# A change to a kernel

A Trainium2 kernel in raw Bass. Each change is traced through the code before it is run; then its result is given, and at the end why.

## The inputs

From the reference program:

~~~python
D_MODEL = 1024
BATCH = 1
SEQ = 128
DEPTH = 2
DEC_BATCH = 1
DEC_SEQ = 1024
PAST_LEN = 128
GRID_W = 64
MLA_HEADS = 6
MLA_Q_RANK = 384
MLA_KV_RANK = 256
MLA_NOPE_DIM = 64
MLA_ROPE_DIM = 32
MLA_V_DIM = 64
MLA_QK_DIM = MLA_NOPE_DIM + MLA_ROPE_DIM
MLA_WIDTH = MLA_HEADS * MLA_V_DIM
FNET_GROUPS = 4
FNET_GROUP_DIM = 64
FNET_WIDTH = FNET_GROUPS * FNET_GROUP_DIM
GQA_HEADS = 6
GQA_KV_HEADS = 2
GQA_HEAD_DIM = 64
GQA_GROUP = GQA_HEADS // GQA_KV_HEADS
GQA_WIDTH = GQA_HEADS * GQA_HEAD_DIM
MIX_WIDTH = MLA_WIDTH + FNET_WIDTH + GQA_WIDTH
IN_SIZES = (MLA_Q_RANK, MLA_KV_RANK, MLA_ROPE_DIM, FNET_WIDTH,
            GQA_WIDTH, GQA_KV_HEADS * GQA_HEAD_DIM, GQA_KV_HEADS * GQA_HEAD_DIM)
IN_WIDTH = sum(IN_SIZES)
D_FF = -(-8 * D_MODEL // (3 * 256)) * 256
ROPE_THETA = 10000.0
EPS = 1e-6
Q_BLOCK = 128
kernel_name = "hybrid_mla_fnet_gqa_diffusion_step"
~~~

The reference program's inputs, by name, type and shape:

~~~text
x_prompt: float32 [1, 128, 1024]
x_sample: float32 [1, 1024, 1024]
cache_mla_ckv: float32 [1, 2, 128, 256]
cache_mla_krope: float32 [1, 2, 128, 32]
cache_gqa_k: float32 [1, 2, 128, 2, 64]
cache_gqa_v: float32 [1, 2, 128, 2, 64]
c: float32 [1, 1024]
c_ctx: float32 [1024]
w_ada: float32 [2, 1024, 6144]
b_ada: float32 [2, 6144]
g_norm1: float32 [2, 1024]
g_norm2: float32 [2, 1024]
w_in: float32 [2, 1024, 1568]
g_q_a: float32 [2, 384]
w_q_up: float32 [2, 384, 576]
g_kv_a: float32 [2, 256]
w_kv_up: float32 [2, 256, 768]
g_q_head: float32 [2, 64]
g_k_head: float32 [2, 64]
w_out: float32 [2, 1024, 1024]
w_ffn_gate: float32 [2, 1024, 2816]
w_ffn_up: float32 [2, 1024, 2816]
w_ffn_down: float32 [2, 2816, 1024]
g_final: float32 [1024]
~~~

## The kernel

This version passes the check below. Parts that the changes do not touch are left out, as marked.

~~~python
from contextlib import ExitStack
import numpy as np
import concourse.bass as bass
from concourse import mybir
F32 = mybir.dt.float32
F32R = mybir.dt.float32r
ALU = mybir.AluOpType
ACT = mybir.ActivationFunctionType
AX_X = mybir.AxisListType.X
P = 128
D_MODEL, DEPTH, EPS = 1024, 2, 1e-6
CTX, LAT, PAST = 128, 1024, 128
T = CTX + LAT
KEYS = CTX + PAST + LAT
KT = KEYS // P
DK = D_MODEL // P
G, GW = 3, T // 3
NOPE, ROPE, VD, HEADS = 64, 32, 64, 6
# ... lines 19 to 36 left out
RING, STAGES = 6, 3
# ... lines 38 to 70 left out
    total, after = [0] * slots, []
# ... lines 72 to 80 left out
TILES, GROUPS = 18, 10
LAST_OF_GROUP = [9 * h + e for h in range(2) for e in (1, 3, 5, 7, 8)]
PAIRS = HEADS
PREP_AT = (3, 5, 7)
# ... lines 85 to 88 left out
def chunk_no(s, c=0):
    if s < 0:
        return chunk_no(s + TILES, c) - PAIR_CHUNKS
# ... lines 92 to 94 left out
def chunks_through(s):
    return chunk_no(s) + len(chunks_of(s))
PAIR_CHUNKS = 50
def products_at(s, first, last):
    if s - 4 in LAST_OF_GROUP:
        return LAST_OF_GROUP.index(s - 4)
    if not first and s + TILES - 4 in LAST_OF_GROUP:
        return LAST_OF_GROUP.index(s + TILES - 4) - GROUPS
# ... lines 103 to 112 stand in the diff
    ctx = ExitStack()
    with ctx:
# ... lines 115 to 119 left out
        at = [0]
        def place(name, shape, dt, offset):
            return nc.alloc_sbuf_tensor_at(name, shape, dt, offset=base + offset)
        def keep(name, shape, dt=F32):
            size = int(np.prod(shape[1:])) * 4
            size += -size % 32
            at[0] += size
            return place(name, shape, dt, at[0] - size)
        x = keep("x", [P, DK, T])
# ... lines 129 to 138 stand in the diff
        probs = place("probs", [P, 2, T], F32, rs_at)
        act_lo = place("act_lo", [P, 2, T], F32R, rs_at)
        ident = keep("ident", [P, P])
        ones = keep("ones", [P, P])
        head_ones = keep("head_ones", [P, P])
        mod = keep("mod", [P, DEPTH * 48, 2])
        vecs = keep("vecs", [P, 80])
        lmod = keep("lmod", [P, 48, 2])
        b_ada_t = keep("b_ada_t", [P, 96])
        lvec = keep("lvec", [P, 32])
        gs = keep("gs", [P, 2, DK, 2])
        silu_c = keep("silu_c", [P, 2, DK])
# ... lines 151 to 159 left out
        def phase(first, *tensors):
            got, off = [], ph + first
            for name, shape, dt in tensors:
                got.append(place(name, shape, dt, off))
                off += int(np.prod(shape[1:])) * 4
            assert off <= room, (tensors[-1][0], off - room)
            return got
# ... lines 167 to 169 left out
        EVB = EV_SLOTS * GW * 4
        ev_q, u_raw, u_hi, u_lo, a_hi, a_lo, r_raw, r_out = phase(
            0, ("ev_q", [P, EV_SLOTS, GW], F32), ("u_raw", [P, 2, T], F32), ("u_hi", [P, 2, T], F32R),
            ("u_lo", [P, 2, T], F32R), ("a_hi", [P, 9, 512], F32R), ("a_lo", [P, 9, 512], F32R),
            ("r_raw", [P, 2, 4, GW], F32), ("r_out", [P, RO_SLOTS, GW], F32))
        cache_t = place("cache_t", [P, 2, P], F32, rs_at + 3 * GW * 4)
        cq_raw, cq_hi, cq_lo, ckv_hi, ckv_lo, nat_out = phase(
            EVB, ("cq_raw", [P, 3, T], F32), ("cq_hi", [P, 3, T], F32R), ("cq_lo", [P, 3, T], F32R),
            ("ckv_hi", [P, 2, KEYS], F32R), ("ckv_lo", [P, 2, KEYS], F32R), ("nat_out", [P, 416], F32))
        cache_in, ctx_in = phase(EVB, ("cache_in", [P, 416], F32), ("ctx_in", [P, 4, P], F32))
        qst, vst, mq_hi, mq_lo, mk_hi, mk_lo, mv, gq2, gk2, gk_lo, gv2, pt_hi, pt_lo, o_both = phase(
            0, ("qst", [P, T], F32), ("vst", [P, KT, VD], F32), ("mq_hi", [P, T], F32R), ("mq_lo", [P, T], F32R),
            ("mk_hi", [P, KEYS], F32R), ("mk_lo", [P, KEYS], F32R), ("mv", [P, KT, P], F32R),
            ("gq2", [P, T], F32R), ("gk2", [P, KEYS], F32R), ("gk_lo", [P, KEYS], F32R), ("gv2", [P, KT, P], F32R),
# ... lines 184 to 192 stand in the diff
            return nc.dram_tensor(name, shape, F32, kind="Internal").ap()
        s_in = dram("s_in", (SCR_ROWS, T))
# ... lines 195 to 198 left out
        s_kn = dram("s_kn", (HEADS, NOPE, KEYS))
        s_kr = dram("s_kr", (ROPE, KEYS))
        s_gq = dram("s_gq", (HEADS, VD, T))
        s_gk = dram("s_gk", (2, VD, KEYS))
        s_v = dram("s_v", (KEYS, 8, VD))
        s_cc = dram("s_cc", (KVR, CTX))
        s_mix = dram("s_mix", (16, 64, T))
        def sem(name):
            return ctx.enter_context(nc.semaphore(name))
        unit_loaded = [sem(f"unit_loaded{i}") for i in range(STAGES)]
# ... lines 209 to 228 left out
        q_loaded, k_loaded, v_loaded = sem("q_loaded"), sem("k_loaded"), sem("v_loaded")
        prep_hi, prep_q, prep_k, prep_v = sem("prep_hi"), sem("prep_q"), sem("prep_k"), sem("prep_v")
# ... lines 231 to 237 stand in the diff
        gate_mm, up_mm, silu_done, act_f, act_h, act_done = (
            sem("gate_mm"), sem("up_mm"), sem("silu_done"), sem("act_f"), sem("act_h"), sem("act_done"))
        down_mm, down_add = sem("down_mm"), sem("down_add")
        pre_loaded, pre_const, pre_ident, pre_tr, pre_vec, pre_silu, pre_tab = (
            sem("pre_loaded"), sem("pre_const"), sem("pre_ident"), sem("pre_tr"), sem("pre_vec"), sem("pre_silu"),
            sem("pre_tab"))
# ... lines 244 to 250 stand in the diff
        w_in_v = a["w_in"].rearrange("l (k p) n -> l p k n", p=P)
        w_q_up_v = a["w_q_up"].rearrange("l (k p) (h n) -> l k p h n", p=P, h=HEADS)
        w_kv_up_v = a["w_kv_up"].rearrange("l (k p) (h c n) -> l k c p h n", p=P, h=HEADS, c=2)
        w_out_v = a["w_out"].rearrange("l (k p) n -> l p k n", p=P)
# ... lines 255 to 261 stand in the diff
            return slice(g * GW, (g + 1) * GW)
        def key_pieces(g):
            if g == 0:
                return [(0, CTX, 0), (CTX, GW, CTX + PAST)]
            return [(0, GW, g * GW + PAST)]
        def halves(g):
            return [(0, 0, CTX), (1, CTX, GW)] if g == 0 else [(1, g * GW, (g + 1) * GW)]
# ... lines 269 to 287 left out
        def settle(eng):
            eng.sem_inc(settled[eng], 1)
        @block.sync
        def _(sp):
            n = 0
            for src, r0, rn in (("c_ctx", 0, 8), ("c", 8, 8)):
                v = a[src] if src == "c_ctx" else a[src].rearrange("a d -> (a d)")
                sp.dma_start(vec_rows[r0:r0 + rn, :], v.rearrange("(k p) -> k p", p=P)).then_inc(pre_loaded, 16)
            sp.dma_start(vec_rows[16:32, :], a["g_norm1"].rearrange("l (k p) -> (l k) p", p=P)).then_inc(pre_loaded, 16)
            sp.dma_start(vec_rows[32:48, :], a["g_norm2"].rearrange("l (k p) -> (l k) p", p=P)).then_inc(pre_loaded, 16)
            sp.dma_start(vec_rows[48:56, :], a["g_final"].rearrange("(k p) -> k p", p=P)).then_inc(pre_loaded, 16)
            sp.dma_start(vec_rows[56:62, :], a["g_q_a"].rearrange("l (k p) -> (l k) p", p=P)).then_inc(pre_loaded, 16)
            sp.dma_start(vec_rows[62:66, :], a["g_kv_a"].rearrange("l (k p) -> (l k) p", p=P)).then_inc(pre_loaded, 16)
            for j, name in enumerate(("g_q_head", "g_k_head")):
                r0 = 66 + 2 * j
                sp.dma_start(vec_rows[r0:r0 + 2, 0:64], a[name]).then_inc(pre_loaded, 16)
                sp.dma_start(vec_rows[r0:r0 + 2, 64:128], a[name]).then_inc(pre_loaded, 16)
                for q in range(4):
                    sp.dma_start(vec_rows[r0 + 4:r0 + 6, 32 * q:32 * q + 32],
                                 a[name][:, 32 * (1 - q % 2):32 * (1 - q % 2) + 32]).then_inc(pre_loaded, 16)
            sp.dma_start(ada_rows[:, :], a["b_ada"].rearrange("l (k p) -> (l k) p", p=P)).then_inc(pre_loaded, 16)
            sp.dma_start(tab_in[:, 0:256], a["t_chan"]).then_inc(pre_loaded, 16)
            sp.dma_start(tab_in[:, 256:512], a["t_ctx"]).then_inc(pre_loaded, 16)
            for i in range(9):
                if i >= 2:
# ... lines 313 to 320 stand in the diff
                    sp.wait_ge(unit_split, l * UNITS + u + 1)
                    settle(sp)
                    dst = w_in_st[:, s, c0:c1 or unit_width(u)]
                    if dst_shape:
                        dst = dst.rearrange("p (k n) -> p k n", n=dst_shape)
                    sp.dma_start(dst, src).then_inc(unit_loaded[s], 16)
                def wait_ev_stored(jobs):
# ... lines 328 to 330 left out
                    for s, v in sorted(need.items()):
                        sp.wait_ge(ev_stored[s], l * EV_TOTAL[s] + v)
                        settle(sp)
# ... lines 334 to 340 left out
                def load_r(r):
# ... lines 342 to 346 left out
                    def get(dst, src):
                        sp.dma_start(dst, src).then_inc(r_loaded[s], 16)
# ... lines 349 to 390 left out
                for k in range(N_QUP):
                    load_unit(U_QUP + k, w_q_up_v[l, k, :, :, 0:NOPE], NOPE, 0, HEADS * NOPE)
                    sp.dma_start(w_in_st[:, (U_QUP + k) % STAGES, HEADS * NOPE:HEADS * (NOPE + ROPE)]
                                 .rearrange("p (h n) -> p h n", n=ROPE), w_q_up_v[l, k, :, :, NOPE:])\
                        .then_inc(unit_loaded[(U_QUP + k) % STAGES], 16)
# ... lines 396 to 398 left out
                for k in range(N_KVUP):
                    load_unit(U_KVUP + k, w_kv_up_v[l, k, 0], NOPE, 0, HEADS * NOPE)
                    sp.dma_start(w_in_st[:, (U_KVUP + k) % STAGES, HEADS * NOPE:HEADS * (NOPE + VD)]
                                 .rearrange("p (h n) -> p h n", n=VD), w_kv_up_v[l, k, 1])\
                        .then_inc(unit_loaded[(U_KVUP + k) % STAGES], 16)
# ... lines 404 to 454 left out
                def store_o(p, pi, g):
                    sp.wait_ge(o_done, pi * GROUPS + g + 1)
# ... lines 457 to 496 stand in the diff
                        sp.wait_ge(mix_split, l * G * DK + i - 3)
                    sp.dma_start(wk[:, i % 4, :], mix_v[k * P:(k + 1) * P, cols(g)]).then_inc(mix_loaded[i % 4], 16)
                for m in range(STAGES, N_OUT):
                    load_unit(U_OUT + m, w_out_v[l, :, :, m * P:(m + 1) * P], P)
                with sp.Fori(0, CHUNKS) as c:
                    for j in range(6):
                        s = (U_FFN + j) % STAGES
                        sp.wait_ge(unit_split, l * UNITS + c * 6 + U_FFN + j + 1)
                        if j < 4:
                            src = (w_gate_v, w_up_v)[j % 2][l, c, j // 2]
                            dst = w_in_st[:, s, :].rearrange("p (k n) -> p k n", n=P)
                        else:
                            src = w_down_v[l, c, j - 4]
                            dst = w_in_st[:, s, :].rearrange("p (k n) -> p k n", n=512)
                        sp.dma_start(dst, src).then_inc(unit_loaded[s], 16)
            for i in range(9):
                sp.wait_ge(y_ev_act, i + 1)
                sp.wait_ge(y_ev_dve, i + 1)
                dst = o["y_prompt"][0] if i == 0 else o["y_sample"][0, (i - 1) * P:i * P, :]
                sp.dma_start(dst, y_out[:, i % 2, :]).then_inc(y_stored[i % 2], 16)
            sp.wait_ge(y_stored[0], 5 * 16)
            sp.wait_ge(y_stored[1], 4 * 16)
            for s in range(EV_SLOTS):
                sp.wait_ge(ev_stored[s], DEPTH * EV_TOTAL[s])
            sp.wait_ge(nat_stored, DEPTH * 48)
        @block.gpsimd
        def _(pool):
            pool.memset(ident[:, :], 0.0).then_inc(pre_ident, 1)
# ... lines 525 to 527 left out
            with pool.Fori(0, DEPTH) as l:
# ... lines 529 to 539 left out
                def split_unit(u):
                    s, st, w = u % RING, u % STAGES, unit_width(u)
                    pool.wait_ge(unit_loaded[st], l * (STAGE_LOADS[st] * 16) + loads_through(u) * 16)
                    wait_slot_used(u - RING)
# ... lines 544 to 592 left out
                def pair(p, last=False):
                    pi = l * PAIRS + p
                    steps = [low_steps(False, pi * 2 + 1), () if last else low_steps(True, pi * 2 + 2)]
                    for s in range(TILES):
                        pool.wait_ge(inv_done, pi * TILES + s + 1)
                        settle(pool)
                        n = P if is_ctx(s) else T
                        pool.tensor_scalar(probs[:, s % 2, 0:n], probs[:, s % 2, 0:n], exp_inv[:, s:s + 1], 1.0,
                                           ALU.mult, ALU.mult).then_inc(p_done, 1)
# ... lines 602 to 609 stand in the diff
                    pair(p)
# ... lines 611 to 616 stand in the diff
                for u in range(U_FFN + 4, U_FFN + 6):
                    split_unit(u)
                with pool.Fori(1, CHUNKS) as c:
                    for j in range(6):
                        s, st = j, j % STAGES
                        n = l * UNITS + c * 6 + U_FFN + j
                        pool.wait_ge(unit_loaded[st], l * (STAGE_LOADS[st] * 16) + c * (6 // STAGES * 16)
# ... lines 624 to 628 left out
                        settle(pool)
# ... lines 630 to 633 left out
            for i in range(G * DK):
                g, k = divmod(i, DK)
                pool.wait_ge(sq_used, (2 * DEPTH + 1) * G * DK + 4)
                pool.wait_ge(stat_rs, DEPTH * STATS + g + 1)
# ... lines 638 to 641 left out
        def _(act):
# ... lines 643 to 672 left out
            with act.Fori(0, DEPTH) as l:
                act.wait_ge(lay_ready, l + 1)
                norm_x(l * STATS, l * (2 * G * DK), 0)
                def store_ev(e, ev):
                    act.wait_ge(ev_done, l * EVJ + e + 1)
                    s = e % EV_SLOTS
                    def put(dst, src):
                        act.dma_start(dst, src).then_inc(ev_stored[s], 16)
# ... lines 681 to 703 left out
                    elif e < E_QUP:
                        j = e - E_DFT - 1
                        r0, c0 = 384 + P * (j // 4), CTX + 256 * (j % 4)
# ... lines 707 to 743 left out
                def r_store(r):
                    kind, t, g = R_JOBS[r]
                    for n, (r_, i, k) in enumerate(R_USES):
# ... lines 747 to 750 left out
                        def put(dst, src):
                            act.dma_start(dst, src).then_inc(r_stored[s], 16)
# ... lines 753 to 798 left out
                def exp_tile(pi, s):
                    act.wait_ge(max_done, pi * TILES + s + 1)
                    if s >= 2:
                        act.wait_ge(t_mm, pi * PAIR_CHUNKS + chunks_through(s - 2))
                    n = P if is_ctx(s) else T
                    nc.scalar.activation(probs[:, s % 2, 0:n], s_place(s)[:, 0:n], ACT.Exp,
                                         bias=neg_max[:, s % TILES:s % TILES + 1],
                                         accum_out=exp_sum[:, s % TILES:s % TILES + 1]).then_inc(exp_done, 1)
                def pair(p, first=False, last=False):
# ... lines 808 to 811 left out
                    for s in steps_of(last):
                        r = s - 2
                        if r < TILES:
                            b, q0 = group_of(r) % 2, P * ((r % 9) % 2)
                            for c, k0, n in chunks_of(r):
                                bank, col = t_place(r, c)
                                act.wait_ge(t_mm, pi * PAIR_CHUNKS + chunk_no(r, c) + 1)
                                if c == 0 and q0 == 0 and (group_of(r) >= 2 or not first):
                                    act.wait_ge(pv_mm, pi * GROUPS + group_of(r) - 1)
# ... lines 821 to 829 left out
                def out_both(pi, s, first, last):
                    g = products_at(s, first, last)
                    if g is not None:
                        n = CTX if g % 5 == 4 else 256
                        act.wait_ge(pv_mm, pi * GROUPS + g + 1)
                        act.wait_ge(o_done, pi * GROUPS + g)
                        nc.scalar.activation(o_both[0:64, 0, 0:n], ps[0:64, 7, 0:n], ACT.Copy)
                        nc.scalar.activation(o_both[0:64, 1, 0:n], ps[64:P, 7, 0:n], ACT.Copy).then_inc(both_done, 1)
# ... lines 838 to 843 left out
                with act.Fori(0, CHUNKS) as c:
                    for j in range(6):
# ... lines 846 to 849 left out
                        nc.scalar.activation(wk[:, j % 2, :], ps[:, 2 * g, 0:GW], ACT.Silu).then_inc(silu_done, 1)
            act.wait_ge(down_add, DEPTH * CHUNKS * G * DK + 6)
            norm_x(DEPTH * STATS, DEPTH * 2 * G * DK, None)
            for i in range(G * DK):
                g, k = divmod(i, DK)
                act.wait_ge(nx_mul, DEPTH * 2 * G * DK + i + 1)
# ... lines 856 to 863 left out
        def _(dve):
            nc.vector.memset(ones[:, :], 1.0).then_inc(unit_split, STAGES)
# ... lines 866 to 874 left out
            nc.vector.tensor_copy(b_ada_t[:, :], ps[:, 4, 128:224]).then_inc(pre_vec, 1)
            nc.vector.tensor_copy(chan_hi[:, :], tab_in[:, 0:256]).then_inc(pre_tab, 1)
            nc.vector.tensor_copy(cseq_hi[:, :, :], tab_in[:, 256:512].rearrange("p (c t) -> p c t", c=2))\
                .then_inc(pre_tab, 1)
            dve.wait_ge(pre_tab, 2)
            nc.vector.tensor_tensor(chan_lo[:, :], tab_in[:, 0:256], chan_hi[:, :].bitcast(F32), ALU.subtract)\
                .then_inc(pre_tab, 1)
            nc.vector.tensor_tensor(cseq_lo[:, :, :], tab_in[:, 256:512].rearrange("p (c t) -> p c t", c=2),
                                    cseq_hi[:, :, :].bitcast(F32), ALU.subtract).then_inc(pre_tab, 1)
            for i in range(9):
                dve.wait_ge(x_tr, 2 * i + 2)
# ... lines 886 to 899 stand in the diff
                dve.wait_ge(stat_y0, stat + 1)
                nc.vector.scalar_tensor_tensor(out=nt[:, 2, :], in0=nt[:, 1, :], scalar=-0.5, in1=nt[:, 1, :],
# ... lines 902 to 905 left out
                nc.vector.scalar_tensor_tensor(out=rs[:, slot, :], in0=nt[:, 2, :], scalar=1.5, in1=nt[:, 1, :],
                                               op0=ALU.add, op1=ALU.mult).then_inc(stat_rs, 1)
            def split_norm(n0):
                for i in range(G * DK):
                    g, k = divmod(i, DK)
# ... lines 911 to 915 left out
            with dve.Fori(0, DEPTH) as l:
                steps = [0]
                def link(ins):
                    steps[0] += 1
# ... lines 920 to 926 stand in the diff
                nc.vector.tensor_copy(lvec[:, 5:9], vecs[:, 66:74].rearrange("p (v l) -> p l v", l=DEPTH)[:, l])
                nc.vector.tensor_copy(lvec[:, 9:17], vecs[:, 16:32].rearrange("p (l k) -> p l k", l=DEPTH)[:, l])
                link(nc.vector.tensor_copy(lvec[:, 17:25],
                                           vecs[:, 32:48].rearrange("p (l k) -> p l k", l=DEPTH)[:, l]))
                q_gains = lvec[:, 5:9].rearrange("p (a b) -> p a b", b=2)[:, :, 0]
                nc.vector.tensor_scalar(q_gains, q_gains, GQA_SCALE, None, ALU.mult)
                def gain_and_scale(which):
                    for c in range(2):
                        ins = nc.vector.scalar_tensor_tensor(
                            out=gs[:, which, :, c], in0=lmod[:, 24 * which + 8:24 * which + 16, c], scalar=1.0,
                            in1=lvec[:, 9 + 8 * which:17 + 8 * which], op0=ALU.add, op1=ALU.mult)
# ... lines 938 to 942 left out
                def dft_high(i):
# ... lines 944 to 950 left out
                    nc.vector.tensor_copy(w_hi[:, u % RING, :], w_in_st[:, st, :]).then_inc(dft_hi, 1)
# ... lines 952 to 1042 left out
                for i, (c0, w) in enumerate(((0, P), (P, P), (256, ROPE), (288, P))):
# ... lines 1044 to 1046 left out
                    nc.vector.tensor_copy(nat_out[:, c0:c0 + w], ps[:, 6 + i % 2, 0:w]).then_inc(tr_ev, 1)
                def inverse(pi, s):
                    dve.wait_ge(exp_done, pi * TILES + s + 1)
                    i = s % TILES
                    nc.vector.reciprocal(exp_inv[:, i:i + 1], exp_sum[:, i:i + 1]).then_inc(inv_done, 1)
                def high_steps(mla, tiles_done, groups_done, y):
# ... lines 1053 to 1061 left out
                    def v_high():
                        dve.wait_ge(v_loaded, (y + 1) * 16)
                        dve.wait_ge(pv_mm, groups_done)
                        nc.vector.tensor_copy(v2[:, :, 0:VD], vst[:, :, :]).then_inc(prep_hi, 1)
                    return q_high, k_high, v_high
                for step in high_steps(True, l * PAIRS * TILES, l * PAIRS * GROUPS, l * 12):
                    step()
                def max_tile(pi, s):
                    dve.wait_ge(s_mm, pi * TILES + s + 1)
                    n = P if is_ctx(s) else T
                    nc.vector.tensor_reduce(neg_max[:, s % TILES:s % TILES + 1], s_place(s)[:, 0:n], AX_X, ALU.max,
                                            negate=True).then_inc(max_done, 1)
                def out_sum(pi, s, first, last):
                    g = products_at(s, first, last)
# ... lines 1076 to 1090 stand in the diff
                             () if last else high_steps(True, pi * TILES + 9, pi * GROUPS + 5, pi * 2 + 2)]
                    if first:
# ... lines 1093 to 1096 left out
                    for s in steps_of(last):
                        r = s - 2
                        if s < TILES and s % 9 + 1 in PREP_AT and steps[s // 9]:
                            steps[s // 9][PREP_AT.index(s % 9 + 1)]()
                        if s < TILES or not last:
                            max_tile(pi, s)
                        if s <= TILES or not last:
                            inverse(pi, s - 1)
                        if r < TILES:
                            b, q0 = group_of(r) % 2, P * ((r % 9) % 2)
                            for c, k0, n in chunks_of(r):
                                bank, col = t_place(r, c)
                                dve.wait_ge(pt_hi_done, pi * PAIR_CHUNKS + chunk_no(r, c) + 1)
                                nc.vector.tensor_tensor(
                                    pt_lo[:, b, k0:k0 + n, q0:q0 + P],
                                    ps[:, bank, col:col + n * P].rearrange("p (k t) -> p k t", t=P),
# ... lines 1113 to 1136 stand in the diff
                for i in range(G * DK):
                    g, k = divmod(i, DK)
# ... lines 1139 to 1143 left out
                def add_gated(m, g, gate, bank, done):
                    for c, c0, c1 in halves(g):
                        ins = nc.vector.scalar_tensor_tensor(
                            out=x[:, m, c0:c1], in0=ps[:, bank, c0 - g * GW:c1 - g * GW],
                            scalar=lmod[:, gate + m, c:c + 1], in1=x[:, m, c0:c1], op0=ALU.mult, op1=ALU.add)
# ... lines 1149 to 1183 left out
        def _(pe):
# ... lines 1185 to 1191 left out
            nc.tensor.transpose(ps[:, 4, 0:74], vec_rows[0:74, :], ident[0:74, 0:74])
            nc.tensor.transpose(ps[:, 4, 128:224], ada_rows[:, :], ident[0:96, 0:96]).then_inc(pre_tr, 1)
            for i in range(9):
                pe.wait_ge(x_loaded[i % 2], (i // 2 + 1) * 16)
                for half in range(2):
                    pe.wait_ge((x_ev_act, x_ev_dve)[half], i)
                    for j in range(4):
                        k = 4 * half + j
                        ins = nc.tensor.transpose(ps[:, half, j * P:(j + 1) * P], x_in[:, i % 2, k * P:(k + 1) * P],
# ... lines 1201 to 1215 stand in the diff
                    pe.wait_ge(sq_done, n0 + i + 1)
                    nc.tensor.matmul(ps[:, 5 + g, 0:GW], ones[:, :], wk[:, i % 4, :], start=(k == 0),
                                     stop=(k == DK - 1)).then_inc(sq_used, 1)
            with pe.Fori(0, DEPTH) as l:
                def unit(u, n):
                    pe.wait_ge(unit_split, l * UNITS + u + 1 + STAGES)
# ... lines 1222 to 1255 left out
                def a_part(i, f, cs):
                    c0 = 256 * f + 128 * cs
# ... lines 1258 to 1305 left out
                for i, (c0, w) in enumerate(((0, P), (P, P), (256, ROPE), (288, P))):
# ... lines 1307 to 1309 left out
                    nc.tensor.transpose(ps[0:w, 6 + i % 2, 0:P], cache_in[:, c0:c0 + w], ident[:, :]).then_inc(tr_mm, 1)
# ... lines 1311 to 1330 left out
                for i, w in enumerate((P, P, ROPE, P)):
                    pe.wait_ge(tr_ev, l * 8 + 3 + i)
                    settle(pe)
                    nc.tensor.transpose(ps[:, 6 + i % 2, 0:w], ctx_in[0:w, i, :], ident[0:w, 0:w]).then_inc(tr_mm, 1)
# ... lines 1335 to 1337 left out
                def scores(pi, s, first):
# ... lines 1339 to 1342 left out
                    if s >= 2:
                        pe.wait_ge(exp_done, pi * TILES + s - 1)
# ... lines 1345 to 1348 left out
                    for c0, n, k0 in parts:
                        if c0 == 1024 and s >= 3 - (not first):
                            pe.wait_ge(pt_lo_done, pi * PAIR_CHUNKS + chunk_no(s - 3) + 1)
# ... lines 1352 to 1359 left out
                def products(pi, g, s):
                    if g % 5 == 0:
                        pe.wait_ge(prep_v, pi * 2 + 1 + g // 5)
                    pe.wait_ge(pt_lo_done, pi * PAIR_CHUNKS + chunks_through(min(s - 3, TILES - 1)))
                    pe.wait_ge(both_done, pi * GROUPS + g)
# ... lines 1365 to 1371 left out
                    ins.then_inc(pv_mm, 1)
                def pair(p, first=False, last=False):
# ... lines 1374 to 1377 left out
                    for s in steps_of(last):
                        if s < TILES or not last:
# ... lines 1380 to 1382 left out
                        if r >= TILES:
# ... lines 1384 to 1386 left out
                        pe.wait_ge(p_done, pi * TILES + r + 1)
                        for c, k0, n in chunks_of(r):
                            bank, col = t_place(r, c)
                            if c == 0 and (s - 1 < TILES or not last):
# ... lines 1391 to 1398 stand in the diff
                                kt = k0 + j
                                ins = nc.tensor.transpose(ps[:, bank, col + j * P:col + (j + 1) * P],
                                                          probs[:, r % 2, kt * P:(kt + 1) * P], ident[:, :])
# ... lines 1402 to 1416 stand in the diff
                pair(5, last=True)
                for u in range(U_OUT, U_FFN):
                    m = u - U_OUT
                    wh, wl = unit(u, P)
                    for g in range(G):
# ... lines 1422 to 1426 left out
                        for k in range(DK):
                            ins = mm3(ps[:, n % 6, 0:GW], wh[:, k, :], wl[:, k, :], h_hi[:, k, cols(g)],
# ... lines 1429 to 1433 left out
                with pe.Fori(0, CHUNKS) as c:
                    c6 = l * (CHUNKS * 6) + c * 6
                    c24 = l * (CHUNKS * G * DK) + c * (G * DK)
                    def ffn_unit(j, n):
                        pe.wait_ge(unit_split, l * UNITS + c * 6 + U_FFN + j + 1 + STAGES)
# ... lines 1439 to 1524 left out
    for name, shape in _OUTS:
# ... lines 1526 to 1529 left out
~~~

## The check

Each version is built for the chip and then run in the instruction-level simulator with its race detector on. The run must end, and the outputs must be finite and agree with the reference within bounds. A version can fail by a data race, a semaphore race, a deadlock, NaN or inf, wrong values, a read of memory that it has not written, or a refusal by the build. The simulator fills memory that was never written with NaN and refuses most reads of bytes that still belong to an earlier tile. The race detector takes semaphore waits and drains, with what follows from them, as order. Queue order serves between TensorE's matmuls and transposes, except in the row-tile case below; on another engine it does not order a compute instruction's write after an earlier compute instruction's read, whatever the distance. It also counts as data races, when nothing orders them, two engines on one PSUM bank and 32-partition quadrant, reads included; two matmuls from different row tiles of one tiling mode into one bank and quadrant; and two Pool instructions in which different Q7 cores both read or both write the same 16 partitions, the cores being counted from each operand's start partition. A wait on an engine's compute instruction covers its earlier compute instructions. Most reads of SBUF or PSUM bytes last written under another tensor's name are refused, padding included.

## Change 1, to the kernel above

~~~diff
--- before.py
+++ after.py
@@ -103,10 +103,9 @@
     return None
 def steps_of(last):
     return range(2, TILES + (4 if last else 2))
-ADA_FIRST = 16
-ADA_OWN = [8, 6, 6, 6, 6]
-ADA_NEXT = [0, 4, 4, 4, 4]
-assert ADA_FIRST + sum(ADA_OWN) == 48 and sum(ADA_NEXT) == ADA_FIRST
+ADA_PRE, ADA_AT = 4, (10, 19)
+ADA_FIRST = 4 * ADA_PRE
+assert 12 - ADA_PRE == 4 * len(ADA_AT)
 def group_of(s):
     return 5 * (s // 9) + (s % 9) // 2
 def build(nc, a, o):
@@ -129,10 +128,12 @@
         w_hi = keep("w_hi", [P, RING, 1024], F32R)
         w_lo = keep("w_lo", [P, RING, 1024], F32R)
         w_in_st = keep("w_stage", [P, STAGES, 1024])
-        ada_buf = place("ada_buf", [P, 2 * RING, DK, P], F32, at[0] - (2 * RING + STAGES) * 4096)
+        ring_at = at[0] - (2 * RING + STAGES) * 4096
+        ada_buf = place("ada_buf", [P, 2, DK, 512], F32, ring_at)
+        ada_row = place("ada_row", [P, 512], F32, ring_at + (RING + 2) * 4096)
+        o_sum = place("o_sum", [P, 2, 256], F32, ring_at + (RING + 3) * 4096)
         wk = keep("wk", [P, 4, GW])
         kst = place("kst", [P, KEYS], F32, at[0] - 4 * GW * 4)
-        o_sum = place("o_sum", [P, 256], F32, at[0] - 4 * GW * 4 + KEYS * 4)
         rs_at = at[0]
         rs = keep("rs", [P, 3, GW])
         nt = keep("nt", [P, 3, GW])
@@ -184,9 +185,10 @@
             ("pt_hi", [P, 2, 9, 256], F32R), ("pt_lo", [P, 2, 9, 256], F32R),
             ("o_both", [P, 2, 256], F32))
         ADA_SLOTS = 4
-        ada_w, vec_rows, ada_rows, tab_in, x_in = phase(
+        ada_w, vec_rows, ada_rows, tab_in, x_in, pre_row = phase(
             0, ("ada_w", [P, ADA_SLOTS, DK, 512], F32), ("vec_rows", [80, P], F32), ("ada_rows", [96, P], F32),
-            ("tab_in", [P, 512], F32), ("x_in", [P, 2, D_MODEL], F32))
+            ("tab_in", [P, 512], F32), ("x_in", [P, 2, D_MODEL], F32),
+            ("pre_row", [P, 2, 512], F32))
         y_out, = phase(0, ("y_out", [P, 2, D_MODEL], F32))
         ps = ctx.enter_context(nc.psum_tensor("ps", [P, 8, 512], F32))
         def dram(name, shape):
@@ -231,7 +233,8 @@
         s_mm, max_done, exp_done, inv_done, p_done = (
             sem("s_mm"), sem("max_done"), sem("exp_done"), sem("inv_done"), sem("p_done"))
         t_mm, pt_hi_done, pt_lo_done = sem("t_mm"), sem("pt_hi_done"), sem("pt_lo_done")
-        pv_mm, both_done, o_done, o_stored = sem("pv_mm"), sem("both_done"), sem("o_done"), sem("o_stored")
+        pv_mm, both_done, o_done = sem("pv_mm"), sem("both_done"), sem("o_done")
+        o_stored = [sem(f"o_stored{i}") for i in range(2)]
         mix_loaded = [sem(f"mix_loaded{i}") for i in range(4)]
         mix_hi, mix_split = sem("mix_hi"), sem("mix_split")
         out_mm, out_add = sem("out_mm"), sem("out_add")
@@ -244,7 +247,9 @@
         x_loaded = [sem(f"x_loaded{i}") for i in range(2)]
         x_tr, x_ev_act, x_ev_dve = sem("x_tr"), sem("x_ev_act"), sem("x_ev_dve")
         ada_loaded = [sem(f"ada_loaded{i}") for i in range(ADA_SLOTS)]
-        late_loaded, late_mm, late_ev = sem("late_loaded"), sem("late_mm"), sem("late_ev")
+        late_loaded, late_mm, late_row, late_tr, late_ev = (
+            sem("late_loaded"), sem("late_mm"), sem("late_row"), sem("late_tr"), sem("late_ev"))
+        ada_row_done, ada_tr = sem("ada_row_done"), sem("ada_tr")
         ada_mm, ada_ev = sem("ada_mm"), sem("ada_ev")
         y_mod, y_tr, y_ev_act, y_ev_dve = sem("y_mod"), sem("y_tr"), sem("y_ev_act"), sem("y_ev_dve")
         y_stored = [sem(f"y_stored{i}") for i in range(2)]
@@ -255,7 +260,6 @@
         w_gate_v = a["w_ffn_gate"].rearrange("l (k p) (c t n) -> l c t p k n", p=P, t=2, n=P)
         w_up_v = a["w_ffn_up"].rearrange("l (k p) (c t n) -> l c t p k n", p=P, t=2, n=P)
         w_down_v = a["w_ffn_down"].rearrange("l (c k p) (h n) -> l c h p k n", k=2, p=P, h=2)
-        w_ada_u = a["w_ada"].rearrange("l (k p) (u n) -> l u p k n", p=P, n=P)
         w_ada_v = a["w_ada"].rearrange("l (k p) (q n) -> l q p k n", p=P, n=512)
         mix_v = s_mix.rearrange("h r t -> (h r) t")
         def cols(g):
@@ -313,8 +317,11 @@
                     sp.wait_ge(x_tr, 2 * (i - 1))
                 src = a["x_prompt"][0] if i == 0 else a["x_sample"][0, (i - 1) * P:i * P, :]
                 sp.dma_start(x_in[:, i % 2, :], src).then_inc(x_loaded[i % 2], 16)
-            for q in range(ADA_FIRST // 4):
-                sp.dma_start(ada_w[:, q, :, :], w_ada_v[0, q]).then_inc(ada_loaded[q], 16)
+            for i in range(DEPTH * ADA_PRE):
+                s = i % ADA_SLOTS
+                if i >= ADA_SLOTS:
+                    sp.wait_ge(ada_mm, i - ADA_SLOTS + 1)
+                sp.dma_start(ada_w[:, s, :, :], w_ada_v[i // ADA_PRE, i % ADA_PRE]).then_inc(ada_loaded[s], 16)
             with sp.Fori(0, DEPTH) as l:
                 def load_unit(u, src, dst_shape=None, c0=0, c1=None):
                     s = u % STAGES
@@ -457,40 +464,39 @@
                     settle(sp)
                     row = p if g < 5 else 10 + p
                     c0, n = (0, CTX) if g % 5 == 4 else (CTX + 256 * (g % 5), 256)
-                    sp.dma_start(s_mix[row, :, c0:c0 + n], o_sum[0:64, 0:n]).then_inc(o_stored, 16)
+                    sp.dma_start(s_mix[row, :, c0:c0 + n], o_sum[0:64, g % 2, 0:n]).then_inc(o_stored[g % 2], 16)
                 load_mla(0, l * 12)
-                def load_ada(p, j, first):
+                def load_ada(p, j):
                     if j == 0:
-                        sp.wait_ge(late_mm, l * 5 + p)
+                        sp.wait_ge(late_mm, l * 8 + (p - 1) * 2)
                         settle(sp)
-                    if first:
-                        src = w_ada_u[l, ADA_FIRST + j]
-                    elif j < ADA_OWN[1]:
-                        src = w_ada_u[l, ADA_FIRST + ADA_OWN[0] + (p - 1) * ADA_OWN[1] + j]
-                    else:
-                        src = w_ada_u[DEPTH - 1, (p - 1) * ADA_NEXT[1] + j - ADA_OWN[1]]
-                    sp.dma_start(ada_buf[:, j, :, :], src).then_inc(late_loaded, 16)
+                    w, k = j // 4, 2 * (j % 4)
+                    sp.dma_start(ada_buf[:, w, k:k + 2, :], w_ada_v[l, ADA_PRE + (p - 1) * 2 + w][:, k:k + 2, :])\
+                        .then_inc(late_loaded, 16)
                 def pair(p, kv, first=False, last=False):
                     pi = l * PAIRS + p
                     load_gqa(p, kv, pi * 2 + 1)
-                    if not first:
-                        for g in range(2):
-                            store_o(p - 1, pi - 1, GROUPS - 2 + g)
-                            if not last:
-                                load_ada(p, g, first)
-                    for g in range(GROUPS if last else GROUPS - 2):
+                    for n in range(GROUPS):
+                        g = n - 2
                         if g == 3 and not last:
                             load_mla(p + 1, pi * 2 + 2)
-                        store_o(p, pi, g)
-                        if not last:
-                            load_ada(p, g if first else g + 2, first)
+                        if g >= 0:
+                            store_o(p, pi, g)
+                        elif not first:
+                            store_o(p - 1, pi - 1, GROUPS + g)
+                        if not first and not last and n < 8:
+                            load_ada(p, n)
+                    if last:
+                        for g in range(GROUPS - 2, GROUPS):
+                            store_o(p, pi, g)
                 pair(0, 0, first=True)
                 with sp.Fori(1, 3) as p:
                     pair(p, 0)
                 with sp.Fori(3, 5) as p:
                     pair(p, 1)
                 pair(5, 1, last=True)
-                sp.wait_ge(o_stored, (l + 1) * PAIRS * GROUPS * 16)
+                for i in range(2):
+                    sp.wait_ge(o_stored[i], (l + 1) * (PAIRS * GROUPS // 2 * 16))
                 for i in range(G * DK):
                     g, k = divmod(i, DK)
                     if i >= 4:
@@ -602,8 +608,8 @@
                         if s % 9 in PREP_AT and steps[s // 9]:
                             steps[s // 9][PREP_AT.index(s % 9)](pi * TILES + s + 1)
                         elif last and s % 9 in PREP_AT:
-                            if s == 9 + PREP_AT[0]:
-                                pool.wait_ge(late_mm, (l + 1) * 5)
+                            if s % 9 == PREP_AT[0]:
+                                pool.wait_ge(late_ev, (l + 1) * 8)
                                 settle(pool)
                             split_unit(U_OUT + PREP_AT.index(s % 9))
                 with pool.Fori(0, 3) as p:
@@ -611,6 +617,9 @@
                 with pool.Fori(3, 5) as p:
                     pair(p)
                 pair(5, last=True)
+                for i in range(2):
+                    pool.wait_ge(o_stored[i], (l + 1) * (PAIRS * GROUPS // 2 * 16))
+                settle(pool)
                 for u in range(U_OUT + STAGES, U_FFN + 4):
                     split_unit(u)
                 norm_mul(l * (2 * G * DK) + G * DK, l * STATS + STATS - G)
@@ -886,14 +895,22 @@
                 nc.vector.tensor_copy(x[:, 4:8, i * P:(i + 1) * P], ps[:, 1, :].rearrange("p (k t) -> p k t", k=4))\
                     .then_inc(x_ev_dve, 1)
             dve.wait_ge(pre_vec, 2)
-            for q in range(ADA_FIRST // 4):
-                dve.wait_ge(ada_mm, q + 1)
-                got = ps[:, 2 + q % 2, 0:8].rearrange("p (n c) -> p n c", c=2)
-                for c in range(2):
-                    ins = nc.vector.tensor_tensor(mod[:, 4 * q:4 * q + 4, c], got[:, :, c], b_ada_t[:, 4 * q:4 * q + 4],
-                                                  ALU.add)
-                ins.then_inc(ada_ev, 1)
-            dve.wait_ge(ada_ev, ADA_FIRST // 4)
+            for i in range(DEPTH * ADA_PRE + 1):
+                if i < DEPTH * ADA_PRE:
+                    dve.wait_ge(ada_mm, i + 1)
+                    if i >= 2:
+                        dve.wait_ge(ada_tr, i - 1)
+                    nc.vector.tensor_copy(pre_row[0:2, i % 2, :], ps[0:2, 2 + i % 2, :]).then_inc(ada_row_done, 1)
+                if i:
+                    l0, q = divmod(i - 1, ADA_PRE)
+                    dve.wait_ge(ada_tr, i)
+                    got = ps[:, 4 + (i - 1) % 2, 0:8].rearrange("p (n c) -> p n c", c=2)
+                    u0 = 48 * l0 + 4 * q
+                    for c in range(2):
+                        ins = nc.vector.tensor_tensor(mod[:, u0:u0 + 4, c], got[:, :, c], b_ada_t[:, u0:u0 + 4],
+                                                      ALU.add)
+                    ins.then_inc(ada_ev, 1)
+            dve.wait_ge(ada_ev, DEPTH * ADA_PRE)
             dve.wait_ge(x_ev_act, 9)
             dve.wait_ge(x_ev_dve, 9)
             def newton(stat, slot):
@@ -920,7 +937,6 @@
                     ins.then_inc(dve_step, 1)
                     dve.wait_ge(dve_step, l * DVE_STEPS + steps[0])
                 mod_l = mod[:, :, :].rearrange("p (l n) c -> p l n c", l=DEPTH)
-                b_l = b_ada_t[:, :].rearrange("p (l n) -> p l n", l=DEPTH)
                 nc.vector.tensor_copy(lmod[:, 0:ADA_FIRST, :], mod_l[:, l, 0:ADA_FIRST])
                 nc.vector.tensor_copy(lvec[:, 0:3], vecs[:, 56:62].rearrange("p (l k) -> p l k", l=DEPTH)[:, l])
                 nc.vector.tensor_copy(lvec[:, 3:5], vecs[:, 62:66].rearrange("p (l k) -> p l k", l=DEPTH)[:, l])
@@ -1076,15 +1092,22 @@
                     if g is not None:
                         n = CTX if g % 5 == 4 else 256
                         dve.wait_ge(both_done, pi * GROUPS + g + 1)
-                        dve.wait_ge(o_stored, (pi * GROUPS + g) * 16)
-                        nc.vector.tensor_tensor(o_sum[0:64, 0:n], o_both[0:64, 0, 0:n], o_both[0:64, 1, 0:n], ALU.add)\
+                        if g >= 2 or not first:
+                            dve.wait_ge(o_stored[g % 2], (pi * (GROUPS // 2) + g // 2) * 16)
+                        nc.vector.tensor_tensor(o_sum[0:64, g % 2, 0:n], o_both[0:64, 0, 0:n], o_both[0:64, 1, 0:n], ALU.add)\
                             .then_inc(o_done, 1)
-                def add_bias(dst, u0, bias):
-                    n = bias.shape[-1]
-                    got = ps[:, 6, 2 * u0:2 * (u0 + n)].rearrange("p (n c) -> p n c", c=2)
+                def ada_chunk(p, w):
+                    n = l * 8 + (p - 1) * 2 + w
+                    dve.wait_ge(late_mm, n + 1)
+                    nc.vector.tensor_copy(ada_row[0:2, :], ps[0:2, 6, :]).then_inc(late_row, 1)
+                    dve.wait_ge(late_tr, n + 1)
+                    got = ps[:, 6, 0:8].rearrange("p (n c) -> p n c", c=2)
+                    dst = mod[:, :, :].rearrange("p (l q n) c -> p l q n c", l=DEPTH, n=4)
+                    bias = b_ada_t[:, :].rearrange("p (l q n) -> p l q n", l=DEPTH, n=4)
+                    q = (p - 1) * 2 + ADA_PRE + w
                     for c in range(2):
-                        ins = nc.vector.tensor_tensor(dst[:, :, c], got[:, :, c], bias, ALU.add)
-                    return ins
+                        ins = nc.vector.tensor_tensor(dst[:, l, q, :, c], got[:, :, c], bias[:, l, q, :], ALU.add)
+                    ins.then_inc(late_ev, 1)
                 def pair(p, first=False, last=False):
                     pi = l * PAIRS + p
                     steps = [high_steps(False, pi * TILES, pi * GROUPS, pi * 2 + 1),
@@ -1113,24 +1136,13 @@
                                     pt_hi[:, b, k0:k0 + n, q0:q0 + P].bitcast(F32), ALU.subtract)\
                                     .then_inc(pt_lo_done, 1)
                         out_sum(pi, s, first, last)
-                    if not last:
-                        dve.wait_ge(late_mm, l * 5 + p + 1)
-                        if first:
-                            add_bias(mod_l[:, l, ADA_FIRST:24], 0, b_l[:, l, ADA_FIRST:24]).then_inc(late_ev, 1)
-                        else:
-                            own = mod[:, :, :].rearrange("p (l g n) c -> p l g n c", l=DEPTH, n=6)
-                            own_b = b_ada_t[:, :].rearrange("p (l g n) -> p l g n", l=DEPTH, n=6)
-                            nxt = mod[:, 48 * (DEPTH - 1):48 * (DEPTH - 1) + ADA_FIRST, :]\
-                                .rearrange("p (g n) c -> p g n c", n=4)
-                            nxt_b = b_ada_t[:, 48 * (DEPTH - 1):48 * (DEPTH - 1) + ADA_FIRST]\
-                                .rearrange("p (g n) -> p g n", n=4)
-                            add_bias(own[:, l, p + 3], 0, own_b[:, l, p + 3])
-                            add_bias(nxt[:, p - 1], 6, nxt_b[:, p - 1]).then_inc(late_ev, 1)
+                        if not first and not last and s in ADA_AT:
+                            ada_chunk(p, ADA_AT.index(s))
                 pair(0, first=True)
                 with dve.Fori(1, 5) as p:
                     pair(p)
                 pair(5, last=True)
-                dve.wait_ge(late_ev, (l + 1) * 5)
+                dve.wait_ge(late_ev, (l + 1) * 8)
                 nc.vector.memset(eps_t[:, 5:6], 0.0)
                 link(nc.vector.tensor_copy(lmod[:, ADA_FIRST:48, :], mod_l[:, l, ADA_FIRST:48]))
                 link(gain_and_scale(1))
@@ -1201,15 +1213,23 @@
                                                   ident[:, :])
                     ins.then_inc(x_tr, 1)
             pe.wait_ge(pre_silu, 1)
-            for q in range(ADA_FIRST // 4):
-                pe.wait_ge(ada_loaded[q], 16)
-                if q >= 2:
-                    pe.wait_ge(ada_ev, q - 1)
-                for j in range(4):
+            for i in range(DEPTH * ADA_PRE + 1):
+                if i < DEPTH * ADA_PRE:
+                    pe.wait_ge(ada_loaded[i % ADA_SLOTS], (i // ADA_SLOTS + 1) * 16)
+                    if i >= 2:
+                        pe.wait_ge(ada_row_done, i - 1)
                     for k in range(DK):
-                        ins = nc.tensor.matmul(ps[:, 2 + q % 2, 2 * j:2 * j + 2], ada_w[:, q, k, j * P:(j + 1) * P],
-                                               silu_c[:, :, k], start=(k == 0), stop=(k == DK - 1))
-                ins.then_inc(ada_mm, 1)
+                        ins = nc.tensor.matmul(ps[0:2, 2 + i % 2, :], silu_c[:, :, k], ada_w[:, i % ADA_SLOTS, k, :],
+                                               start=(k == 0), stop=(k == DK - 1))
+                    ins.then_inc(ada_mm, 1)
+                if i:
+                    pe.wait_ge(ada_row_done, i)
+                    if i >= 3:
+                        pe.wait_ge(ada_ev, i - 2)
+                    for j in range(4):
+                        ins = nc.tensor.transpose(ps[:, 4 + (i - 1) % 2, 2 * j:2 * j + 2],
+                                                  pre_row[0:2, (i - 1) % 2, j * P:(j + 1) * P], ident[0:2, 0:2])
+                    ins.then_inc(ada_tr, 1)
             def sum_squares(n0):
                 for i in range(G * DK):
                     g, k = divmod(i, DK)
@@ -1391,8 +1411,10 @@
                                 pe.wait_ge(exp_done, pi * TILES + s)
                             if c == 1 and (r >= 1 or not first):
                                 pe.wait_ge(pt_lo_done, pi * PAIR_CHUNKS + chunks_through(r - 1))
+                            if c == 1 and r == 9 and not first and not last:
+                                pe.wait_ge(late_ev, l * 8 + (p - 1) * 2 + 1)
                             if c == 1 and r == 0 and not first:
-                                pe.wait_ge(late_ev, l * 5 + p)
+                                pe.wait_ge(late_ev, l * 8 + (p * 2 - 2 if not last else 8))
                             if c == 2 and g is not None:
                                 pe.wait_ge(both_done, pi * GROUPS + g + 1)
                             for j in range(n):
@@ -1402,15 +1424,22 @@
                             ins.then_inc(t_mm, 1)
                             if c == 0 and g is not None:
                                 products(pi, g, s)
-                    if not last:
-                        units = 8 if first else 10
-                        pe.wait_ge(late_loaded, l * (48 * 16) + (8 * 16 if first else p * (10 * 16) + 8 * 16))
-                        pe.wait_ge(pt_lo_done, pi * PAIR_CHUNKS + chunks_through(TILES - 2))
-                        for j in range(units):
-                            for k in range(DK):
-                                ins = nc.tensor.matmul(ps[:, 6, 2 * j:2 * j + 2], ada_buf[:, j, k, :], silu_c[:, :, k],
-                                                       start=(k == 0), stop=(k == DK - 1))
-                        ins.then_inc(late_mm, 1)
+                        if not first and not last and s in ADA_AT:
+                            ada_chunk(p, ADA_AT.index(s))
+                def ada_chunk(p, w):
+                    pi = l * PAIRS + p
+                    n = l * 8 + (p - 1) * 2 + w
+                    pe.wait_ge(late_loaded, n * (4 * 16) + 4 * 16)
+                    pe.wait_ge(pt_lo_done, pi * PAIR_CHUNKS + chunks_through(ADA_AT[w] - 3))
+                    for k in range(DK):
+                        ins = nc.tensor.matmul(ps[0:2, 6, :], silu_c[:, :, k], ada_buf[:, w, k, :],
+                                               start=(k == 0), stop=(k == DK - 1))
+                    ins.then_inc(late_mm, 1)
+                    pe.wait_ge(late_row, n + 1)
+                    for j in range(4):
+                        ins = nc.tensor.transpose(ps[:, 6, 2 * j:2 * j + 2], ada_row[0:2, j * P:(j + 1) * P],
+                                                  ident[0:2, 0:2])
+                    ins.then_inc(late_tr, 1)
                 pair(0, first=True)
                 with pe.Fori(1, 5) as p:
                     pair(p)
~~~

### Trace

1. Hunks in order.
 - Constants: `ADA_PRE, ADA_AT = 4, (10, 19)`, `ADA_FIRST = 16`; the OWN/NEXT lists go.
 - Placement: `ada_buf` becomes [P,2,8,512] at `ring_at`; `ada_row` sits at ring slot 8, and `o_sum` becomes [P,2,256] at ring slot 9.
 - Phase: `pre_row` is added.
 - Semaphores: `o_stored` becomes a pair; `late_row`, `late_tr`, `ada_row_done`, `ada_tr` are new.
 - Views: `w_ada_u` goes.
 - SP: eight preamble loads; `load_ada` issues eight loads per middle pair on `late_loaded`; stores alternate `o_stored`.
 - Pool: waits on `late_ev` and `o_stored`.
 - DVE: preamble row copies and bias adds; `ada_chunk` twice per middle pair.
 - PE: [2,512] matmuls into banks 2, 3 and 6, then transposes into banks 4, 5 and 6.

2. Ring bytes. `ada_buf` takes 2*8*512*4 = 32768 bytes, eight slots of 4096 (0 to 7). `ada_row` takes 2048 in slot 8, `o_sum` 2048 in slot 9, so they are disjoint. Slots 6 to 11 are `w_lo`, making slot 9 `w_lo` slot 3. The Pool FFN loop uses `s = j` for unit U_FFN+j, so U_FFN is a multiple of 6. With eight out units, U_OUT % 6 is 4, and the units split during the last pair take slots 4, 5 and 0. They miss `w_lo` slots 2 and 3, and the slots of `ada_buf` that they overwrite are covered by `pool.wait_ge(late_ev, (l + 1) * 8)`. Slots 1 to 3 follow the two `o_stored` waits.

3. Preamble. i runs 0 to 8. At i=0 PE fills bank 2, rows 0:2; DVE copies it to `pre_row` slot 0. At i=1 PE fills bank 3, waits `ada_row_done` 1 and transposes into bank 4. At i=2 bank 2 is refilled after `ada_row_done >= 1`, and at i=3 transpose bank 4 is reused after `ada_ev >= 1`. DVE rewrites `pre_row` at i=2 after `ada_tr >= 1`. At i=8 only the tail runs. SP reuses slot 0 at i=4 after `ada_mm >= 1`; each slot has its own semaphore with one load outstanding. Bank 4's earlier `b_ada_t` copy precedes DVE's row copy on the same engine, and PE's bank-4 write waits for that row copy. Columns 0:16 of `mod` are written for both layers.

4. Operands: `silu_c[:, :, k]` is [128,2] stationary and the moving operand is 512 wide, which fills one bank. The transposes read [2,128] with `ident[0:2, 0:2]`. DVE's bias add takes one PSUM input and one SBUF input. All are legal.

5. `o_sum` slots. For g=2 of pair 0, DVE waits `o_stored[0] >= 16`. For g=-2 the value is (pi*5 - 1)*16, matching the four earlier even stores of the previous pair. For g=9 it is (pi*5 + 4)*16 on slot 1. Each slot has one store in flight, because the DVE write that leads to the next store waits for the former one. At layer 1 the skipped waits for g=0 and 1 are covered by the Pool's waits at the end of layer 0, whose splits PE must await.

6. Bank 6. The first chunk at s=10 follows r=8, a one-chunk context tile, and waits for `pt_lo_done` through tile 7. Tile 9's c == 1 transposes wait `late_ev` for the first chunk. The second chunk at s=19 follows r=17, again a context tile, with `pt_lo_done` through 16. The next pair's r == 0, c == 1 waits `p * 2 - 2`, or 8 at the last. The body of `t_place` is left out, but the added guards fit c == 1 using bank 6. PE's wait on `late_row` is served by DVE at the same s, after work PE has already issued, so no cycle shows.

7. `late_loaded`. SP's order in a middle pair is store_o(previous, 8), load 0; store_o(previous, 9), load 1; store g=0, load 2; g=1, load 3; g=2, load 4; then, after `load_mla`, g=3, load 5; g=4, load 6; g=5, load 7. All eight use `.then_inc(late_loaded, 16)`. PE waits `late_loaded >= n * (4 * 16) + 4 * 16`. For l=0, p=1, w=0, n=0, that is 64. Loads 0 to 3 sum to 64. Can load 4 contribute before all of them land?

8. Load 4 has no wait of its own: `if j == 0:` guards only the first. It follows `store_o(p, pi, 2)`, which waits `o_done >= pi * 10 + 3`. `products_at` gives g=2 at s - 4 = 5, that is s=9; PE, ACT and DVE finish g=2 at s=9. PE's `ada_chunk(p, 0)` comes at the end of s=10. So load 4 may be issued before PE reaches its wait. The chain to `o_done` passes through attention work only; no line in it waits on `late_loaded` or otherwise on load 3 having landed.

9. The increments are therefore not separated. The Trainium skill's DMA page says a completion is up to 16 separate +1 writes, that completion is not FIFO per issuing engine, and that two DMAs in flight on one semaphore let a wait pass before the earlier has landed. Fifteen of load 3's increments with one from load 4 make 64 while part of load 3's rows is missing. PE would then read `ada_buf[:, 0, 6:8, :]` early. That is a wait that different increments can meet. Loads 5 and 6 could likewise arrive before a late PE.

10. The second chunk's wait, 128, covers all eight loads, and the next pair's load 0 waits `late_mm` for both chunks, so only the w=0 waits are exposed. The count in the removed code (8 or 10 units per pair) covered every load outstanding, so this exposure is new. The same author gave `o_stored` two semaphores where two stores can now be in flight; `late_loaded` received no such split.

11. Weighing: buffers, banks and counts elsewhere close. The fault at `late_loaded` for w=0 is structural, met in pair 1 of layer 0, whatever timing occurs. The same missing order leaves the matmul's read of load 3's bytes unordered, so a data-race report is the second possibility. The forecast is a semaphore race on `late_loaded`.

Verdict before the run: it fails with a semaphore race (chance of passing: 10 in 100).

### Result

The version failed with a semaphore race.

~~~text
SemaphoreRace: SP (I-1145) increments semaphore 203:late_loaded from 64 to 80 and is not ordered after PE (I-12474)'s wait for it >= 64, which can be met by SP (I-1113) (incremented it to 48), SP (I-1127) (incremented it to 64) and also by SP (I-1127) (incremented it to 64) and this update: on hardware the wait may pass after either.
~~~

## Trying a fix

Step 9 found it: I-1145 is load 4, raising late_loaded from 64 to 80 beside the PE wait for 64; I-1113 and I-1127 are loads 2 and 3. Each `ada_buf` half gets its own count.

~~~diff
--- before.py
+++ after.py
@@ -248,6 +248,7 @@
         x_tr, x_ev_act, x_ev_dve = sem("x_tr"), sem("x_ev_act"), sem("x_ev_dve")
         ada_loaded = [sem(f"ada_loaded{i}") for i in range(ADA_SLOTS)]
-        late_loaded, late_mm, late_row, late_tr, late_ev = (
-            sem("late_loaded"), sem("late_mm"), sem("late_row"), sem("late_tr"), sem("late_ev"))
+        late_loaded = [sem(f"late_loaded{i}") for i in range(2)]
+        late_mm, late_row, late_tr, late_ev = (
+            sem("late_mm"), sem("late_row"), sem("late_tr"), sem("late_ev"))
         ada_row_done, ada_tr = sem("ada_row_done"), sem("ada_tr")
         ada_mm, ada_ev = sem("ada_mm"), sem("ada_ev")
@@ -473,5 +474,5 @@
                     w, k = j // 4, 2 * (j % 4)
                     sp.dma_start(ada_buf[:, w, k:k + 2, :], w_ada_v[l, ADA_PRE + (p - 1) * 2 + w][:, k:k + 2, :])\
-                        .then_inc(late_loaded, 16)
+                        .then_inc(late_loaded[w], 16)
                 def pair(p, kv, first=False, last=False):
                     pi = l * PAIRS + p
@@ -1430,5 +1431,5 @@
                     pi = l * PAIRS + p
                     n = l * 8 + (p - 1) * 2 + w
-                    pe.wait_ge(late_loaded, n * (4 * 16) + 4 * 16)
+                    pe.wait_ge(late_loaded[w], l * (4 * 4 * 16) + p * (4 * 16))
                     pe.wait_ge(pt_lo_done, pi * PAIR_CHUNKS + chunks_through(ADA_AT[w] - 3))
                     for k in range(DK):
~~~

Each semaphore gains 64 per middle pair and 256 per layer, so `l * 256 + p * 64` counts every load outstanding on it. The next pair's load 0 waits for both chunks through late_mm, which orders later increments after both PE waits. One more semaphore is used. The main risk is a hidden fault at bank 6 or in the o_sum reuse, since `t_place` is left out; the printed guards favour a pass. Chance of passing: 77 in 100.

The patched version passed the check.

The run confirms the split, which cures the fault: each PE wait now counts all the loads issued so far on its own semaphore. It adds no wait and gives up no overlap and no part of the change, only one more semaphore. It does not compare the alternative of holding load 4 behind PE's first-chunk wait, and the patched version was not run on a chip. The bank 6 and `o_sum` risks named in the forecast did not show.

## Why change 1 failed

The rule is in the message and in the Trainium skill's DMA page: up to 16 engines post separate +1 writes, so two DMAs in flight on one semaphore can satisfy a wait before the earlier one has landed. The removed code had one PE wait at the end of a pair, which counted all of that pair's loads, and the next pair's first load waited for `late_mm`.

A chip can be harmed: the matmul could read stale bytes of `ada_buf[:, 0, 4:6, :]` or `ada_buf[:, 0, 6:8, :]`. The skill reports such stale reads on trn2; for this kernel it is not run.

The trace in hindsight. The forecast of the trace was right. Steps 7 to 9 decided it: the sum at the first chunk's wait, load 4 gated at s = 9, PE's wait at s = 10.

Step 9 is false in "Loads 5 and 6 could likewise arrive before a late PE". Load 5 follows `store_o` for g=3, which needs `o_done` of pi * 10 + 4; that product is issued at s - 4 = 7, so s = 11, after PE has passed the wait at s = 10. Load 6 is later still. Only load 4 is exposed.

Steps 2 and 6 rest partly on left-out lines: the unit numbering, `chunks_of` and `t_place`. The failing run settled only the `late_loaded` doubt; the patched version then passed with the buffers and banks of those steps unchanged. The data race named second in step 11 was not reported, and its cause goes with the same split.

To carry over. When one wait for a batch of DMAs is split into earlier partial waits on the same semaphore, check for each that every increment it does not count is ordered after the wait, or after the increments that it counts. If one is ordered after neither, give the batches separate semaphores or add the missing order.
